# A change to a kernel

A Trainium2 kernel in raw Bass. Each change is traced through the code before it is run; then its result is given, and at the end why.

## The inputs

From the reference program:

~~~python
D_MODEL = 1024
BATCH = 1
SEQ = 512
DEPTH = 1
HEAD_DIM = 64
MIX_WIDTH = D_MODEL
ATTN_WIDTH = MIX_WIDTH // 2
ATTN_Q_HEADS = ATTN_WIDTH // HEAD_DIM
ATTN_KV_HEADS = 2
KV_WIDTH = ATTN_KV_HEADS * HEAD_DIM
WINDOW = 128
ATTN_BLOCK = 128
RWKV_WIDTH = MIX_WIDTH // 4
RWKV_HEADS = RWKV_WIDTH // HEAD_DIM
DECAY_LORA = 64
ICLR_LORA = 64
RWKV_LN_EPS = 64e-5
GLA_VAL_WIDTH = MIX_WIDTH // 4
GLA_HEADS = 4
GLA_VAL_DIM = GLA_VAL_WIDTH // GLA_HEADS
GLA_KEY_WIDTH = GLA_VAL_WIDTH // 2
GLA_KEY_DIM = GLA_KEY_WIDTH // GLA_HEADS
GLA_GATE_LORA = 16
GLA_GATE_NORMALIZER = 16.0
GLA_CHUNK = 64
IN_SPLITS = (ATTN_WIDTH, KV_WIDTH, KV_WIDTH, ATTN_WIDTH,
             3 * RWKV_WIDTH, RWKV_WIDTH,
             GLA_KEY_WIDTH, GLA_KEY_WIDTH, GLA_VAL_WIDTH, GLA_VAL_WIDTH)
IN_WIDTH = 2 * ATTN_WIDTH + 2 * KV_WIDTH + 4 * RWKV_WIDTH + 2 * GLA_KEY_WIDTH + 2 * GLA_VAL_WIDTH
NORM_EPS = 1e-6
DEPTH_2 = 2
N_META = 16
BLOCK_Q = 128
ROPE_THETA = 10000.0
RMS_EPS = 1e-6
def setup_inputs(seed=0):
    out = dict(first_inputs(seed))
    for name, value in second_inputs(seed + 1).items():
        if name != "x":
            out[name + "_2"] = value
    return out
def setup_inputs(seed=0):
    import zlib
    import numpy as np
    out = dict(_drawn_inputs(seed))
    spreads = {}
    factors = {'attn_sinks': 4.357,
     'rwkv_mu_w': 8.0,
     'rwkv_a0': 4.001,
     'rwkv_k_k': 5.165,
     'rwkv_k_a': 2.887,
     'rwkv_ln_w': 3.394,
     'rwkv_ln_b': 4.687,
     'gla_gk_b': 3.448,
     'gla_norm_w': 3.373,
     'da_lambda_q1_2': 8.0,
     'da_subln_2': 3.265,
     'dsa_norm_2': 4.327,
     'dsa_idx_k_norm_2': 5.623,
     'ffn_norm_2': 2.877,
     'ffn_conv_b_2': 2.923}
    for name, (base, spread) in spreads.items():
        noise = np.random.default_rng([zlib.crc32(name.encode()), seed]).standard_normal(out[name].shape)
        drawn = base * np.exp(spread * noise) if base else spread * noise
        out[name] = __import__('jax').numpy.asarray(drawn.astype(out[name].dtype))
    for name, factor in factors.items():
        out[name] = (out[name] * factor).astype(out[name].dtype)
    return out
~~~

## The kernel

This version passes the check below. Parts that the changes do not touch are left out, as marked.

~~~python
import math
from contextlib import ExitStack
import numpy as np
from concourse import mybir
P = 128
D = 1024
KT = D // P
T1 = 512
META = 16
T2 = T1 + META
HALF = T2 // 2
KEEP = META - 4
# ... lines 13 to 18 left out
SPLIT = 2
# ... lines 20 to 33 left out
N_ADA = 16
N_QUADS = 3
N_GATE = 8
N_IN1 = 25
# ... lines 38 to 42 left out
S_IN1 = N_ADA
# ... lines 44 to 55 left out
def build(nc, ins, out_t):
# ... lines 57 to 63 left out
    def sb(name, shape, dt=F32):
        return ctx.enter_context(nc.sbuf_tensor(name, shape, dt))
    def sem(name):
        return ctx.enter_context(nc.semaphore(name))
    class Steps:
        def __init__(self, eng, counter):
            self.eng, self.counter, self.n = eng, counter, 0
        def did(self, ins):
            ins.then_inc(self.counter, 1)
            self.n += 1
            return ins
        def settle(self):
            self.eng.wait_ge(self.counter, self.n)
        def link(self, ins):
            self.did(ins)
            self.settle()
    psum = ctx.enter_context(nc.psum_tensor("banks", [P, 8, 512], F32))
    h = sb("h", [P, KT, T2])
    cols = sb("cols", [P, NCOL])
    ident = sb("ident", [P, P])
# ... lines 84 to 87 left out
    rs = sb("rs", [P, T2])
# ... lines 89 to 100 left out
    ARENA = 31040
    arena = first.enter_context(nc.sbuf_tensor("arena", [P, ARENA], F32))
    ring = first.enter_context(nc.sbuf_tensor("ring", [P, RING, KT * P], F32))
    hn_raw = first.enter_context(nc.sbuf_tensor("hn_raw", [P, KT * (T2 + 1)], F32))
# ... lines 105 to 107 left out
    class Carve:
        def __init__(self, base, size):
            self.base, self.size, self.at = base, size, 0
        def take(self, *dims):
            n = int(np.prod(dims))
            v = self.base[:, self.at:self.at + n]
            self.at += n
            assert self.at <= self.size, (self.at, self.size)
            names = "abcd"[:len(dims)]
            if len(dims) == 1:
                return v
            return v.rearrange("p (" + " ".join(names) + ") -> p " + " ".join(names), **dict(zip(names[:-1], dims[:-1])))
    def col(name, i=0, n=1):
        a = COL[name][0] + i
        return cols[:, a:a + n]
# ... lines 123 to 125 left out
    rgate = c1.take(2, T1)
    ggate = c1.take(2, T1)
    mix_at = c1.at
    mix = c1.take(8, T1)
# ... lines 130 to 133 left out
    zb = c1.take(6, T1 + 1)
    c1.take(10)
    sg = c1.take(2, T1)
    asig = c1.take(2, T1)
    front = c1.at
    gq = c1.take(T1)
    gk = c1.take(T1)
    gv = c1.take(2, T1)
# ... lines 142 to 144 left out
    att_at = c1.at
# ... lines 146 to 151 left out
    tail_at = c1.at
# ... lines 153 to 155 left out
    gk1_w = arena[:, c1.at:c1.at + KT * 32].rearrange("p (k m) -> p k m", k=KT)
    dmix = c1.take(T1)
    cond = c1.take(D)
    gate_w = c1.take(D)
    loraM = gate_w.rearrange("p (k m) -> p k m", k=KT)
    h1_tail_at = c1.at
    c1.take(4, T1)
# ... lines 163 to 182 stand in the diff
    r_tok = cr.take(16, 4, 64)
    r_x = cr.take(16, 2, 64)
# ... lines 185 to 203 stand in the diff
    ck = Carve(hn_raw, KT * (T2 + 1))
    r_t = ck.take(16, 64)
# ... lines 206 to 209 left out
    y1_buf = Carve(arena[:, front:ARENA], ARENA - front).take(KT, T1)
# ... lines 211 to 219 left out
    class Overlay:
        def __init__(self):
            self.at = 0
        def take(self, name, at, dims):
            if at > self.at:
                rounded.enter_context(nc.sbuf_tensor("ahead_of_" + name, [P, at - self.at], F32))
            self.at = at + int(np.prod(dims))
            return rounded.enter_context(nc.sbuf_tensor(name, [P, *dims], F32R))
# ... lines 228 to 259 left out
    cb.at = ARENA2 - 8 * 2 * T2 - 5 * 1024
# ... lines 261 to 286 left out
    heads_out.enter_context(nc.sbuf_tensor("ahead_of_o_lo", [P, 2 * T2], F32))
    o_lo = heads_out.enter_context(nc.sbuf_tensor("o_lo", [P, KT, T2], F32R))
    heads_out.enter_context(nc.sbuf_tensor("ahead_of_o_hi", [P, ARENA2 - 8 * 2 * T2 - 10 * T2], F32))
# ... lines 290 to 292 left out
    third.enter_context(nc.sbuf_tensor("tables_again", [P, 2 * T2], F32))
# ... lines 294 to 322 left out
    S = {n: sem(n) for n in names}
    block = ctx.enter_context(nc.Block())
    def bank(b, n=T1):
        return psum[:, b, 0:n]
# ... lines 327 to 333 left out
    def pair(g, parts=P):
# ... lines 335 to 344 left out
    ITEMS = 31
    ALONE = 17
# ... lines 347 to 369 left out
    def r_bank(i, b):
        return psum[:, 4 * i + b, :]
# ... lines 372 to 378 left out
        return 2 + 2 * (c - 1) + i + 1
    def g_e(lv):
# ... lines 381 to 387 stand in the diff
        return v.rearrange("p (n a w) -> p n a w", a=2, w=1 << lv)[:, :, late, :]
    TILES = [(n, min(P, T2 - n * P)) for n in range(5)]
# ... lines 390 to 437 left out
        hd, n = DA_UNITS[v]
# ... lines 439 to 480 left out
        mm = nc.tensor.matmul
# ... lines 482 to 488 left out
        def both(g, w, x, j, k, first, last, parts=ALL):
# ... lines 490 to 500 left out
        def project(s0, groups, v, free, after=None, parts=ALL, between=None, parts_of=None, pair_of=lambda g: g):
# ... lines 502 to 787 left out
        project(S_DA, range(3, N_DA), 2, da_free, da_after, between=da_between, pair_of=da_pair)
# ... lines 789 to 864 left out
        project(S_DSA, range(N_DSA), 4, dsa_free, dsa_after, between=index_scores, parts_of=dsa_parts, pair_of=dsa_pair)
# ... lines 866 to 966 left out
        A = nc.scalar.activation
# ... lines 968 to 1159 left out
        st.link(A(k_inv, k_inv, ACT.Ln, bias=eps_col))
        A(k_inv, k_inv, ACT.Exp, scale=-0.5).then_inc(S["once_act"], 1)
# ... lines 1162 to 1198 left out
    def weight_low(ve, n):
        ve.wait_ge(S["w_hi_done"], n - S_SPLIT + 1)
        nc.vector.tensor_tensor(ring_lo(n), ring_slot(n), ring_hi(n).bitcast(F32), ALU.subtract).then_inc(S["w_split_d"], 1)
    def vector_block2(ve, st):
        V = nc.vector
# ... lines 1204 to 1469 left out
        st.did(V.scalar_tensor_tensor(out=cosT, in0=cosT, scalar=-0.125, in1=rs[:, :], op0=ALU.mult, op1=ALU.mult))
        st.link(V.scalar_tensor_tensor(out=sinT, in0=sinT, scalar=-0.125, in1=rs[:, :], op0=ALU.mult, op1=ALU.mult))
# ... lines 1472 to 1492 left out
        V.scalar_tensor_tensor(out=k_inv, in0=bank(6), scalar=1.0 / P, in1=k_rs, op0=ALU.mult, op1=ALU.mult).then_inc(S["once_dve"], 1)
# ... lines 1494 to 1536 left out
        taken = 0
# ... lines 1538 to 1569 left out
        last = KT - 1
# ... lines 1571 to 1587 left out
    def _(sp):
        sp.dma_start(c_col, ins["c_col"]).then_inc(S["c_in"], 16)
        sp.dma_start(ident[:, :], ins["ident"]).then_inc(S["ident_in"], 16)
        for k, half in ((0, "x_in"), (4, "x_in_2")):
            sp.dma_start(h[:, k:k + 4, META:T2], ins["xT"][:, k:k + 4, :]).then_inc(S[half], 16)
        sp.dma_start(cols[:, :], ins["columns"]).then_inc(S["params_in"], 16)
        sp.dma_start(loraW, ins["weights"][S_IN1].rearrange("p (k m) -> p k m", k=KT)).then_inc(S["lora_in"], 16)
        sp.dma_start(gk1_w, ins["gk1"]).then_inc(S["lora_in"], 16)
        for r in range(RING):
            sp.dma_start(ring[:, r, :], ins["weights"][r]).then_inc(w_loaded[r], 16)
        def refill(n):
            if n < S_IN1 + RING1:
                sp.wait_ge(S["slot_used"], n - RING + 1)
            elif n >= S_SPLIT + RING1:
                sp.wait_ge(*split_of(n - RING1))
            sp.dma_start(ring_slot(n), ins["weights"][n]).then_inc(ring_loaded(n)[0], 16)
        for n in range(RING, S_IN1):
            refill(n)
        for n in range(S_SPLIT, S_IN1 + 6):
# ... lines 1607 to 1614 stand in the diff
                          (reset64[:, :], "reset64"), (reset128[:, :], "reset128")):
# ... lines 1616 to 1626 stand in the diff
                m = 4 * ((i - 8) % 2 if i < 10 else (i - 10) % 4) + r
                dst = (qi_sb if i < 10 else qs if i < 14 else kz)[:, m // 2, :]
                for half, src in enumerate((rope_t(i, 0), rope_t(i, 3))):
                    at = 64 * (m % 2) + 32 * half
                    t = LATER if i < 10 else slice(0, T2)
                    sp.dma_start(dst[at:at + 32, t], src[32 * r:32 * r + 32, t]).then_inc(scattered[i % 2], 16)
        for i in range(8, 18):
            dsa_scatter(i)
        def store(a, k, end):
            sp.wait_ge(S["final_done"], KT * a + end)
            sp.dma_start(out_t[:, k:end, END[a].start - META:END[a].stop - META], h[:, k:end, END[a]]).then_inc(S["out_stored"], 16)
# ... lines 1638 to 1640 left out
        sp.wait_ge(S["out_stored"], 16 * 6)
    @block.tensor
    def _(pe):
        mm = nc.tensor.matmul
# ... lines 1645 to 1715 left out
        def in1(item, g, between=None):
            w = split_slot(S_IN1 + g)
            free_bank(item)
            for k in range(KT):
                if g == 1:
                    pe.wait_ge(S["hn_ready"], k + 1)
                last = three(in_bank(item), w, k, h1_hi(k), h1_lo(k), k == 0, k == KT - 1)
                if k == KT - 1:
                    last.then_inc(S["slot_used"], 1)
                if between:
                    between(k)
# ... lines 1727 to 1743 left out
        def s1_scores(u):
            n, g = units[u]
            lo = max(0, n - 1) * P
            w = (n + 1) * P - lo
            if u >= 2:
                pe.wait_ge(S["s1_soft"], u - 1)
            else:
                pe.wait_ge(S["in1_evac"], ALONE)
            for s in range(2):
                r = slice(64 * s, 64 * s + 64)
                last = mm(psum[:, 2 * (u % 2) + s, 0:w], q1[r, g, n * P:(n + 1) * P], k1[r, lo:lo + w], start=True, stop=True)
            last.then_inc(S["s1_scores"], 1)
# ... lines 1756 to 1766 left out
        def s1_values(u):
            n, g = units[u]
            blocks = 2 if n else 1
            pe.wait_ge(S["s1_pt"], u + 1)
            if u == 0:
                pe.wait_ge(S["v1_tok"], 1)
            if u >= 1:
                pe.wait_ge(S["s1_out"], u)
            for b in range(blocks):
                for s in range(2):
                    r = slice(64 * s, 64 * s + 64)
                    last = mm(psum[r, 7, 0:P], v1tok[:, max(0, n - 1) + b, r],
                              pt1[:, u % 2, (s * blocks + b) * P:(s * blocks + b + 1) * P], start=b == 0, stop=b == blocks - 1)
            last.then_inc(S["s1_pv"], 1)
        def s1_step(u):
            s1_transposes(u)
            if u + 1 < 16:
# ... lines 1784 to 1797 stand in the diff
            return last
        def spread_columns(out, src):
            for n in range(4):
                for s in range(2):
# ... lines 1802 to 1830 stand in the diff
            if c >= 2:
                pe.wait_ge(S["g_ost"], c - 1)
            t = slice(c * P, (c + 1) * P)
            for j in range(2):
                o = psum[:, c % 2, j * P:(j + 1) * P]
                if c:
                    mm(o, g_s[:, c - 1, j * P:(j + 1) * P], g_qe[:, t], start=True, stop=False)
                for q in range(2):
# ... lines 1839 to 1872 stand in the diff
        last.then_inc(S["r_sums"], 1)
        for j in range(2):
            pe.wait_ge(S["g_osq"], j + 1)
            column_sums(psum[:, 6 + j, 0:8], g_o_sq(j)).then_inc(S["g_osum"], 1)
# ... lines 1877 to 1887 left out
        pe.wait_ge(S["r_inputs"], 6)
# ... lines 1889 to 1936 left out
        for lv in range(6):
# ... lines 1938 to 2008 left out
        for g in range(N_OUT):
# ... lines 2010 to 2014 left out
            last.then_inc(S["slot_used"], 1)
# ... lines 2016 to 2022 left out
        mm(bank(1), ones[:, :], hn1[:, KT - 1, 0:T1], start=False, stop=True).then_inc(S["norm_sum"], 1)
        tensor_block2(pe)
    @block.gpsimd
    def _(pool):
        g = nc.gpsimd
        g.memset(zb[:, :, 0:1], 0.0).then_inc(S["zeroed"], 1)
        def g_distance(lv):
# ... lines 2030 to 2032 left out
            g.tensor_tensor(g_half(e, lv, 1), b[:, :, 1 << lv:2 << lv], edge, ALU.subtract)
# ... lines 2034 to 2048 stand in the diff
                if lv == 1:
# ... lines 2050 to 2058 left out
    def _(act):
        A = nc.scalar.activation
        st = Steps(act, S["act_step"])
# ... lines 2062 to 2064 left out
        A(c_pad[:, :, 0:1], c_col.rearrange("p (k o) -> p k o", o=1), ACT.Silu).then_inc(S["c_silu"], 1)
# ... lines 2066 to 2081 left out
        def take(item):
            if item == 1:
                act.wait_ge(S["slot_used"], S_SPLIT)
            elif item < 8 and item != 0:
                act.wait_ge(S["slot_used"], S_IN1 + item)
            elif item == 0:
                act.wait_ge(S["lora_done"], 1)
            elif item < 13:
                act.wait_ge(S["lora_done"], 2 + item - 8)
            else:
                act.wait_ge(S["slot_used"], S_IN1 + item - 6 + 1)
            return in_bank(item)
# ... lines 2094 to 2131 left out
        A(v1tok, psum[:, 7, 0:512].rearrange("p (a b) -> p a b", a=4), ACT.Copy).then_inc(S["v1_tok"], 1)
        def s1_exp(u):
            n, g = divmod(u, 4)
            w = 256 if n else P
            act.wait_ge(S["s1_soft"], u + 1)
# ... lines 2137 to 2141 left out
        def s1_copy(u):
            n, g = divmod(u, 4)
            w = 4 * P if n else 2 * P
            act.wait_ge(S["s1_trans"], u + 1)
# ... lines 2146 to 2153 stand in the diff
            take(ALONE + j)
            evac(dst, ALONE + j, scale=f).then_inc(done, 1)
        def g_power(lv):
            act.wait_ge(S["g_diff"], lv + 1)
            A(g_e(lv), g_e(lv), ACT.Exp, scale=1.0 / 16).then_inc(S["g_exp"], 1)
# ... lines 2159 to 2204 stand in the diff
        act.wait_ge(S["g_ost"], 4)
        for j in range(2):
            A(g_o_sq(j), g_o[:, j, :], ACT.Square).then_inc(S["g_osq"], 1)
# ... lines 2208 to 2210 left out
        def r_tokens(k):
            act.wait_ge(S["r_tokps"], k + 1)
            m = 2 * TURNS[k]
            A(r_tok[:, m:m + 2, :, :], psum[:, 4 * (k % 2) + 3, :].rearrange("p (u q m) -> p u q m", u=2, q=4), ACT.Copy).then_inc(S["r_toksb"], 1)
        def r_copy(dst, i, b, **kw):
            return A(items(dst, i), r_bank(i, b).rearrange("p (u m) -> p u m", u=8), ACT.Copy, **kw)
        for lv in range(6):
# ... lines 2218 to 2270 left out
    def _(ve):
        V = nc.vector
        st = Steps(ve, S["dve_step"])
# ... lines 2274 to 2319 left out
        def h1_low(k):
# ... lines 2321 to 2323 left out
            else:
                ve.wait_ge(S["slot_used"], S_SPLIT)
            V.tensor_tensor(h1_lo(k), h1[:, k, 1:T1 + 1], h1_hi(k).bitcast(F32), ALU.subtract).then_inc(S["hn_ready"], 1)
# ... lines 2327 to 2338 left out
        weight_low(ve, S_SPLIT)
        for k in range(4, KT):
            h1_low(k)
# ... lines 2342 to 2348 stand in the diff
        def gate_sum(j):
            ve.wait_ge(S["c_silu"], 2)
            ve.wait_ge(S["gate_in"], 16 * (j + 1))
            if j:
                ve.wait_ge(S["gate_used"], j)
            V.tensor_tensor_reduce(out=gate_w, in0=gate_w, in1=cond, scale=1.0, scalar=0.0,
# ... lines 2355 to 2367 stand in the diff
            w = 256 if n else P
            o = 24 + 8 * (u % 2)
            ve.wait_ge(S["s1_scores"], u + 1)
            if u >= 2:
                ve.wait_ge(S["s1_trans"], u - 1)
            for s in range(2):
                st.did(V.tensor_tensor_reduce(out=p1[:, u % 2, s, 0:w], in0=psum[:, 2 * (u % 2) + s, 0:w],
# ... lines 2375 to 2380 left out
            V.tensor_scalar(small[:, o + 2:o + 4], small[:, o:o + 2], -1.0, None, ALU.mult).then_inc(S["s1_soft"], 1)
# ... lines 2382 to 2390 left out
        def s1_gate(u):
            n, g = divmod(u, 4)
            t = slice(n * P, (n + 1) * P)
            ve.wait_ge(S["s1_pv"], u + 1)
            V.tensor_tensor(mix[:, g, t], psum[:, 7, 0:P], agate[:, g, t], ALU.mult).then_inc(S["s1_out"], 1)
        s1_max(0)
# ... lines 2397 to 2421 stand in the diff
            ve.wait_ge(S["g_exp"], lv + 1 if lv < 3 else lv + 3)
            V.tensor_tensor(g_ql[:, lv % 2, :].rearrange("p (n w) -> p n w", w=1 << lv), g_half(gq, lv, 1), g_half(g_e(lv), lv, 1), ALU.mult)
            V.tensor_tensor(g_kl[:, lv % 2, :], gk, g_e(lv), ALU.mult).then_inc(S["g_lvl"], 1)
        def g_take(lv):
            if lv == 0:
# ... lines 2427 to 2433 stand in the diff
                    at = g_at[:, hd:hd + 2, :].rearrange("p h (n a w) -> p h n a w", a=2, w=1 << lv)[:, :, :, 1, :]
                    shape = [P, 2, T1 // 2]
                    V.copy_predicated(at, glamask[:, lv:lv + 1, :].to_broadcast(shape).rearrange("p h (n w) -> p h n w", w=1 << lv),
                                      psum[:, b:b + 2, 0:T1 // 2].rearrange("p h (n w) -> p h n w", w=1 << lv)).then_inc(S["g_taken"], 1)
                else:
                    for h in (hd, hd + 1):
                        last = V.copy_predicated(g_at[:, h, :].rearrange("p (c m) -> p c m", c=4), diagmask[:, :].rearrange("p (a m) -> p a m", a=1).to_broadcast([P, 4, P]),
                                                 psum[:, b + h - hd, :].rearrange("p (c m) -> p c m", c=4))
                    last.then_inc(S["g_taken"], 1)
        zr, zk, zv = (zb[:, 2 * q:2 * q + 2, 1:T1 + 1] for q in range(3))
        def g_state():
            ve.wait_ge(S["g_sd"], 1)
            for c, at in enumerate(G_STATE_AT):
                st.did(V.tensor_tensor(g_s[:, c, :], psum[:, at[0], at[1]:at[1] + 256], gblock[:, :], ALU.mult))
            st.settle()
# ... lines 2449 to 2501 stand in the diff
        masks = rmask[:, 0:256].rearrange("p (a m) -> p a m", a=1).to_broadcast([P, 2, 256])
        def masked(b):
            ve.wait_ge(S["r_prod"], b + 1)
            V.tensor_tensor(r_pr[:, 2 * b:2 * b + 2].rearrange("p u q m -> p u (q m)"), psum[:, b, :].rearrange("p (u m) -> p u m", u=2),
                            masks, ALU.mult).then_inc(S["r_masked"], 1)
        def first_level(i):
            ve.wait_ge(S["r_masked"], 4 * i + 4)
            V.tensor_tensor(items(r_n[:, 0], i), items(r_pr, i)[:, :, 0, :], lvlmask[:, 0:1, :].to_broadcast([P, 8, 64]), ALU.mult).then_inc(S["r_n0"], 1)
# ... lines 2510 to 2526 stand in the diff
        first_level(1)
        for i in range(2):
# ... lines 2529 to 2531 left out
            V.tensor_tensor(items(r_x, i)[:, :, 0, :], r_bank(i, 0).rearrange("p (u m) -> p u m", u=8), eye64(8), ALU.add).then_inc(S["x_upd"], 1)
        for lv in range(1, 5):
            for i in range(2):
                for b in range(2):
# ... lines 2536 to 2538 left out
                    V.tensor_tensor(x, x, r_bank(i, 1 + b).rearrange("p (u a m) -> p u a m", u=4, a=2), ALU.add).then_inc(S["x_upd"], 1)
        for i in range(2):
            ve.wait_ge(S["r_xps"], 16 + i + 1)
            x = items(r_x, i)[:, :, 1, :]
            V.tensor_tensor(x, x, r_bank(i, 1).rearrange("p (u m) -> p u m", u=8), ALU.add).then_inc(S["x_upd"], 1)
# ... lines 2544 to 2565 left out
        def out_low(j):
            k = MIX_ORDER[j]
            ve.wait_ge(S["x_hi"], KT + j + 1)
            V.tensor_tensor(mix_lo(k), mix[:, k, :], mix_hi(k).bitcast(F32), ALU.subtract).then_inc(S["hn_ready"], 1)
        for i in range(2):
            ve.wait_ge(S["r_norm_pe"], i + 1)
            V.scalar_tensor_tensor(out=sg[:, i, :], in0=r_bank(i, 1), scalar=-1.0 / 64, in1=sg[:, i, :], op0=ALU.mult, op1=ALU.add).then_inc(S["r_norm_dve"], 1)
        out_low(0)
        out_low(1)
        for i in range(2):
            ve.wait_ge(S["r_norm_pe"], i + 3)
            V.tensor_scalar(r_cols[:, 16 + 8 * i:24 + 8 * i], r_bank(i, 3)[:, 0:8], 1.0 / 64, 64e-5, ALU.mult, ALU.add).then_inc(S["r_norm_dve"], 1)
        out_low(2)
        out_low(3)
        for i in range(2):
            ve.wait_ge(S["r_norm_act"], i + 3)
            V.reciprocal(r_cols[:, 16 + 8 * i:24 + 8 * i], r_cols[:, 16 + 8 * i:24 + 8 * i]).then_inc(S["r_norm_dve"], 1)
        out_low(4)
# ... lines 2584 to 2592 stand in the diff
            ve.wait_ge(S["norm_sq"], KT + g + 1)
            if g > 1:
                ve.wait_ge(S["y_sum"], g - 1)
            V.tensor_tensor(hn1[:, 0, 0:T1], hn1[:, 0, 0:T1], hn1[:, g, 0:T1], ALU.add).then_inc(S["y_sum"], 1)
        for g in range(N_OUT - SPLIT):
            if g > 1:
                add_squares(g - 1)
            weight_low(ve, S_OUT1 + g + SPLIT)
# ... lines 2601 to 2604 left out
        ve.wait_ge(S["gate_used"], N_GATE)
        st.link(V.tensor_tensor(ada[:, 16:24], ada[:, 16:24], col("ada_b", 16, 8), ALU.add))
        st.link(V.tensor_tensor(small[:, 16:24], ada[:, 16:24], col("norm_post", 0, 8), ALU.mult))
        V.tensor_tensor(stat2[:, 0:2], col("lam_q", 0, 2), col("lam_k", 0, 2), ALU.mult).then_inc(S["once_dve"], 1)
# ... lines 2609 to 2612 left out
def _groups(w):
    k, m = w.shape
    return w.reshape(k // P, P, m // P, P).transpose(2, 1, 0, 3).reshape(m // P, P, k)
# ... lines 2616 to 2629 left out
def _layout(a):
# ... lines 2631 to 2634 left out
    aq, ak, av, ag, rkv, rg, gq, gk, gv, gg = np.split(w_in, cut[:-1], axis=1)
# ... lines 2636 to 2649 left out
    ada_order = np.array([[2 * q, 2 * q + 1, 8 + 2 * q, 9 + 2 * q] for q in range(N_QUADS)] + [[6, 14, 7, 15]]).reshape(-1)
    streams = [
# ... lines 2652 to 2658 stand in the diff
        _groups(mixed_up(up[0])), _down(down[0]),
        _groups(np.concatenate([ki, swapped(ki, 1)], axis=1)), _groups(_rope_split(qi, 8)),
        _groups(_rope_split(dq, 16)), _groups(_rope_split(dk, 16)), _groups(dv),
        _groups(one["dsa_w_o_2"]),
        _groups(mixed_up(up[1])), _down(down[1]),
    ]
    weights = np.concatenate(streams, axis=0)
    assert weights.shape[0] == N_SLOTS, (weights.shape, N_SLOTS)
# ... lines 2667 to 2704 left out
def _constants():
# ... lines 2706 to 2722 left out
    for n in range(7):
        s = 1 << n
        late = q.reshape(-1, 2, s)[:, 1, :].reshape(1, -1)
# ... lines 2726 to 2739 left out
def kernel(**inputs):
# ... lines 2741 to 2744 left out
    ins = {k[3:]: nc.dram_tensor(k, v.shape, mybir.dt.from_np(v.dtype), kind="ExternalInput").ap() for k, v in arrays.items()}
# ... lines 2746 to 2750 left out
~~~

## The check

Each version is built for the chip and then run in the instruction-level simulator with its race detector on. The run must end, and the outputs must be finite and agree with the reference within bounds. A version can fail by a data race, a semaphore race, a deadlock, NaN or inf, wrong values, a read of memory that it has not written, or a refusal by the build. The simulator fills memory that was never written with NaN and refuses most reads of bytes that still belong to an earlier tile. The race detector takes semaphore waits and drains, with what follows from them, as order. Queue order serves between TensorE's matmuls and transposes, except in the row-tile case below; on another engine it does not order a compute instruction's write after an earlier compute instruction's read, whatever the distance. It also counts as data races, when nothing orders them, two engines on one PSUM bank and 32-partition quadrant, reads included; two matmuls from different row tiles of one tiling mode into one bank and quadrant; and two Pool instructions in which different Q7 cores both read or both write the same 16 partitions, the cores being counted from each operand's start partition. A wait on an engine's compute instruction covers its earlier compute instructions. Most reads of SBUF or PSUM bytes last written under another tensor's name are refused, padding included.

## Change 1, to the kernel above

~~~diff
--- before.py
+++ after.py
@@ -163,20 +163,21 @@
     cg = Carve(arena[:, att_at:ARENA], ARENA - att_at)
     g_b = norm_tmp[:, 0:T1]
     g_d = cg.take(2, T1)
+    g_sq = g_d
     g_ql = cg.take(2, T1 // 2)
-    g_sq = cg.take(2, T1)
+    g_kl = cg.take(2, T1)
+    g_qe = cg.take(T1)
+    g_vt = cg.take(4, 256)
+    g_kd = arena[:, att_at + cg.at:att_at + cg.at + T1]
+    g_s = cg.take(3, 256)
+    g_kt = cg.take(4, P)
     g_cols = cg.take(16)
-    g_kl = cg.take(2, T1)
-    g_vt = cg.take(4, 256)
-    g_kt = cg.take(4, P)
-    g_s = cg.take(3, 256)
-    g_qe = cg.take(T1)
+    assert att_at + cg.at <= tail_at
+    cg.at = tail_at - att_at
+    g_at = cg.take(4, T1)
     g_es = cg.take(2, T1)
     g_end = att_at - front + cg.at
-    ch = Carve(hn_raw, KT * (T2 + 1))
-    g_at = ch.take(4, T1)
-    g_kd = ch.take(T1)
-    g_o = ch.take(2, T1)
+    g_o = arena[:, front:front + 2 * T1].rearrange("p (j t) -> p j t", j=2)
     cr = Carve(arena[:, front:ARENA], ARENA - front)
     r_pr = cr.take(16, 4, 64)
     r_tok_at = cr.at
@@ -185,19 +186,22 @@
     r_n = cr.take(2, 16, 64)
     cr.at = max(cr.at, g_end)
     r_e_flat = cr.take(3 * 2 * T1)
-    r_kk = cr.take(2, T1)
     r_el = cr.take(16)
     r_cols = cr.take(32)
+    assert front + cr.at <= h1_tail_at
+    cr.at = max(cr.at, h1_tail_at - front)
+    r_zs = cr.take(2, T1)
+    r_kk = gv
     r_e = r_e_flat.rearrange("p (e i t) -> p e i t", e=3, i=2)
     r_zr = r_e_flat[:, 0:4 * T1].rearrange("p (q m t) -> p m q t", q=2, m=16)
     r_z2 = r_e_flat[:, 4 * T1:6 * T1].rearrange("p (m t) -> p m t", m=16)
-    r_z1 = r_kk.rearrange("p i t -> p (i t)").rearrange("p (m t) -> p m t", m=16)
+    r_z1 = r_zs.rearrange("p i t -> p (i t)").rearrange("p (m t) -> p m t", m=16)
     E_DEC, E_UP, E_DOWN = 0, 1, 2
     agate_flat = agate.rearrange("p k t -> p (k t)")
     r_b = agate_flat[:, 0:2 * T1].rearrange("p (i t) -> p i t", i=2)
     r_bon = agate_flat[:, 2 * T1:4 * T1].rearrange("p (i t) -> p i t", i=2)
     r_dec = sg
-    r_sq = mix[:, 4:6, :]
+    r_sq = r_bon
     r_mt = r_n[:, 0, :, :]
     r_s = r_n[:, 1, :, :]
     r_t1 = r_x[:, :, 0, :]
@@ -381,7 +385,9 @@
         return (low, glow, gz, g_es[:, 0, :], g_es[:, 1, :], low, glow)[lv]
     def y1(g):
         return y1_buf[:, g, :]
-    G_STATE_AT = ((7, 0), (7, 256), (4, 0))
+    G_STATE_AT = ((7, 0), (7, 256), (6, 0))
+    BESIDE = 64
+    G_SCORES_AT = (67, 73, 78, 83, 88, 93, 98, 103)
     def g_o_sq(j):
         return g_sq[:, j, :]
     def g_half(v, lv, late):
@@ -1607,8 +1613,16 @@
             refill(n)
         sp.dma_start(lora2, ins["lora2"]).then_inc(S["c_in"], 16)
         sp.dma_start(alibi, ins["alibi"]).then_inc(S["tables_in"], 16)
+        def gate_tile(j):
+            if j:
+                sp.wait_ge(S["gate_used"], j)
+            else:
+                sp.wait_ge(S["lora_done"], 1)
+            sp.dma_start(gate_w, ins["gate_w"][j]).then_inc(S["gate_in"], 16)
         for n in range(S_IN1 + 6, S_IN1 + 10):
             refill(n)
+            if n > S_IN1 + 6:
+                gate_tile(n - S_IN1 - 7)
         sp.dma_start(h[:, :, 0:META], ins["metaT"]).then_inc(S["meta_in"], 16)
         for dst, name in ((bones, "bones"), (causalf[:, :], "causalf"), (rmask[:, :], "rmask"),
                           (lvlmask[:, :, :], "lvlmask"), (glamask[:, :, :], "glamask"), (diagmask[:, :], "diagmask"), (gblock[:, :], "gblock"),
@@ -1616,11 +1630,8 @@
             sp.dma_start(dst, ins[name]).then_inc(S["consts_in"], 16)
         for n in range(S_IN1 + 10, S_DA):
             refill(n)
-            j = n - S_IN1 - 19
-            if 0 <= j < N_GATE:
-                if j:
-                    sp.wait_ge(S["gate_used"], j)
-                sp.dma_start(gate_w, ins["gate_w"][j]).then_inc(S["gate_in"], 16)
+            if n - S_IN1 - 7 < N_GATE:
+                gate_tile(n - S_IN1 - 7)
         def dsa_scatter(i):
             sp.wait_ge(S["rope_done"], i + 1)
             for r in range(4):
@@ -1784,14 +1795,6 @@
                 s1_scores(u + 1)
             if u >= 1:
                 s1_values(u - 1)
-        for g in range(11, N_IN1):
-            def between(k, at=8 * (g - 11)):
-                if at + k == 0:
-                    s1_scores(0)
-                if (at + k) % 7 == 6:
-                    s1_step((at + k) // 7)
-            in1(g + 6, g, between=between)
-        s1_values(15)
         def column_sums(out, src):
             for n in range(4):
                 last = mm(out[:, 2 * n:2 * n + 2], src[:, n * P:(n + 1) * P], bones[:, 0:P:64], start=True, stop=True)
@@ -1802,29 +1805,22 @@
                     last = mm(out[64 * s:64 * s + 64, n * P:(n + 1) * P], src[:, 2 * n + s:2 * n + s + 1].to_broadcast([P, 64]), ident[:, :],
                               start=True, stop=True)
             return last
-        def g_scores(lv):
+        def g_scores(lv, pair):
             if lv < 7:
                 pe.wait_ge(S["g_lvl"], lv + 1)
-            if lv == 1:
-                pe.wait_ge(S["g_trc"], 3)
-                pe.wait_ge(S["g_sc"], 1)
-            elif lv:
-                pe.wait_ge(S["g_taken"], 2 * (lv - 1))
-            if lv == 2:
-                pe.wait_ge(S["r_pointwise"], 1)
-                for i in range(2):
-                    last = column_sums(psum[:, 2, 256 + 8 * i:264 + 8 * i], r_sq[:, i, :])
-                last.then_inc(S["r_sums"], 1)
+            if lv == 0:
+                pe.wait_ge(S["s1_soft"], 16)
+            else:
+                pe.wait_ge(S["g_taken"], 2 * (lv - 1) + pair + 1)
             for c in range(4):
                 t = slice(c * P, (c + 1) * P)
-                for hd in range(4):
+                for hd in (2 * pair, 2 * pair + 1):
                     r = slice(32 * hd, 32 * hd + 32)
-                    b = 4 * (lv % 2) + hd
                     if lv < 7:
                         o = slice(c * 64, (c + 1) * 64)
-                        last = mm(psum[:, b, o], g_kl[r, lv % 2, t], g_ql[r, lv % 2, o], start=True, stop=True)
+                        last = mm(psum[:, hd, o], g_kl[r, lv % 2, t], g_ql[r, lv % 2, o], start=True, stop=True)
                     else:
-                        last = mm(psum[:, b, t], gk[r, t], gq[r, t], start=True, stop=True)
+                        last = mm(psum[:, hd, t], gk[r, t], gq[r, t], start=True, stop=True)
                     if c == 3:
                         last.then_inc(S["g_score"], 1)
         def g_outputs(c):
@@ -1839,34 +1835,64 @@
                     e = j * P + 64 * q
                     last = mm(o[64 * q:64 * q + 64], g_vt[:, c, e:e + 64], g_at[:, 2 * j + q, t], start=c == 0, stop=True)
             last.then_inc(S["g_ops"], 1)
-        pe.wait_ge(S["in1_evac"], ITEMS)
-        pe.wait_ge(S["s1_out"], 16)
-        for j in range(2):
+        def g_values_turned(j):
+            pe.wait_ge(S["in1_evac"], ALONE + 8)
+            pe.wait_ge(S["s1_pt"], 16)
+            pe.wait_ge(S["s1_out"], 16)
             for c in range(4):
-                last = nc.tensor.transpose(psum[:, 4 + j, c * P:(c + 1) * P], gv[:, j, c * P:(c + 1) * P], ident[:, :])
+                last = nc.tensor.transpose(psum[:, 6 + j, c * P:(c + 1) * P], gv[:, j, c * P:(c + 1) * P], ident[:, :])
             last.then_inc(S["g_tr"], 1)
-        g_scores(0)
-        pe.wait_ge(S["g_qk"], 1)
-        for c in range(3):
-            last = nc.tensor.transpose(psum[:, 6, c * P:(c + 1) * P], g_kd[:, c * P:(c + 1) * P], ident[:, :])
-        last.then_inc(S["g_tr"], 1)
-        pe.wait_ge(S["g_trc"], 3)
-        for c, at in enumerate(G_STATE_AT):
-            last = mm(psum[:, at[0], at[1]:at[1] + 256], g_kt[:, c, :], g_vt[:, c, :], start=True, stop=True)
-        last.then_inc(S["g_sd"], 1)
-        for lv in range(1, 8):
-            g_scores(lv)
-        pe.wait_ge(S["g_taken"], 14)
-        pe.wait_ge(S["r_inputs"], 4)
-        for i in range(2):
-            last = spread_columns(bank(2 + i), r_cols[:, 8 * i:8 * i + 8])
-        last.then_inc(S["r_sums"], 1)
+        def g_keys_turned():
+            pe.wait_ge(S["g_qk"], 1)
+            pe.wait_ge(S["g_trc"], 1)
+            for c in range(3):
+                last = nc.tensor.transpose(psum[:, 6, c * P:(c + 1) * P], g_kd[:, c * P:(c + 1) * P], ident[:, :])
+            last.then_inc(S["g_tr"], 1)
+        def g_states():
+            pe.wait_ge(S["g_trc"], 3)
+            for c, at in enumerate(G_STATE_AT):
+                last = mm(psum[:, at[0], at[1]:at[1] + 256], g_kt[:, c, :], g_vt[:, c, :], start=True, stop=True)
+            last.then_inc(S["g_sd"], 1)
+        def key_norms():
+            pe.wait_ge(S["g_sc"], 1)
+            pe.wait_ge(S["r_pointwise"], 1)
+            for i in range(2):
+                last = column_sums(psum[:, 6, 8 * i:8 * i + 8], r_sq[:, i, :])
+            last.then_inc(S["r_sums"], 1)
+        def key_norms_spread():
+            pe.wait_ge(S["r_inputs"], 4)
+            for i in range(2):
+                last = spread_columns(bank(6 + i), r_cols[:, 8 * i:8 * i + 8])
+            last.then_inc(S["r_sums"], 1)
+        def beside(p):
+            if p == 0:
+                s1_scores(0)
+            if p < BESIDE and p % 4 == 3:
+                s1_step(p // 4)
+            if p == 66:
+                s1_values(15)
+            if p in (68, 69):
+                g_values_turned(p - 68)
+            if p == 71:
+                g_keys_turned()
+            if p == 75:
+                g_states()
+            if p == 81:
+                key_norms()
+            if p == 92:
+                key_norms_spread()
+            for pair in range(2):
+                if p - pair in G_SCORES_AT:
+                    g_scores(G_SCORES_AT.index(p - pair), pair)
+        for g in range(11, N_IN1):
+            def between(k, at=8 * (g - 11)):
+                beside(at + k)
+            in1(g + 6, g, between=between)
         pe.wait_ge(S["g_taken"], 16)
         pe.wait_ge(S["g_qk"], 2)
-        g_outputs(0)
-        g_outputs(1)
-        g_outputs(2)
-        g_outputs(3)
+        for c in range(4):
+            g_outputs(c)
+        pe.wait_ge(S["in1_evac"], ITEMS)
         pe.wait_ge(S["r_inputs"], 5)
         for i in range(2):
             last = mm(bank(4 + i), bones, r_bon[:, i, :], start=True, stop=True)
@@ -2034,15 +2060,12 @@
             g.tensor_tensor(g_half(e, lv, 0), edge, b[:, :, 0:1 << lv], ALU.subtract).then_inc(S["g_diff"], 1)
         pool.wait_ge(S["g_cum"], 1)
         pool.wait_ge(S["lora_done"], 6)
-        for lv in range(3):
+        for lv in range(5):
             g_distance(lv)
-        pool.wait_ge(S["slot_used"], S_IN1 + N_IN1)
+        pool.wait_ge(S["s1_soft"], 16)
         g.memset(g_at, 0.0).then_inc(S["g_zero"], 1)
-        pool.wait_ge(S["s1_out"], 16)
-        pool.wait_ge(S["s1_pv"], 16)
-        for lv in range(3, 7):
-            if lv >= 5:
-                pool.wait_ge(S["g_lvl"], lv - 4)
+        for lv in range(5, 7):
+            pool.wait_ge(S["g_lvl"], lv - 4)
             g_distance(lv)
         for lv in range(1, 6):
             for i in range(2):
@@ -2146,8 +2169,8 @@
             if u >= 2:
                 act.wait_ge(S["s1_pv"], u - 1)
             A(pt1[:, u % 2, 0:w], psum[:, 6, 0:w], ACT.Copy).then_inc(S["s1_pt"], 1)
-        LATE = ([(zb[:, j, 1:T1 + 1], 1.0) for j in range(6)] + [(gq, 32.0 ** -0.5), (gk, 1.0)] + [(gv[:, j, :], 1.0) for j in range(2)]
-                + [(rgate[:, j, :], 1.0) for j in range(2)] + [(ggate[:, j, :], 1.0) for j in range(2)])
+        LATE = ([(zb[:, j, 1:T1 + 1], 1.0) for j in range(4)] + [(gq, 32.0 ** -0.5), (gk, 1.0)] + [(gv[:, j, :], 1.0) for j in range(2)]
+                + [(zb[:, j, 1:T1 + 1], 1.0) for j in range(4, 6)] + [(rgate[:, j, :], 1.0) for j in range(2)] + [(ggate[:, j, :], 1.0) for j in range(2)])
         def late(j):
             dst, f = LATE[j]
             ahead(11 + j)
@@ -2159,46 +2182,51 @@
         taken = 0
         s1_exp(0)
         for u in range(16):
-            while 8 * taken + 7 <= 7 * u + 6 and taken < 14:
+            while 8 * taken + 7 <= 4 * u + 3:
                 late(taken)
                 taken += 1
             s1_copy(u)
             if u + 1 < 16:
                 s1_exp(u + 1)
-            if 8 <= u < 11:
+            if 8 <= u < 13:
                 g_power(u - 8)
-        while taken < 14:
-            late(taken)
-            taken += 1
         act.wait_ge(S["g_cum"], 2)
         A(g_d[:, 1, :], g_d[:, 1, :], ACT.Exp, scale=1.0 / 16).then_inc(S["g_exp"], 1)
         A(g_d[:, 0, :], g_b, ACT.Exp, scale=1.0 / 16).then_inc(S["g_exp"], 1)
         for j in range(2):
             act.wait_ge(S["g_tr"], j + 1)
-            A(g_vt[:, :, j * P:(j + 1) * P], psum[:, 4 + j, 0:512].rearrange("p (c m) -> p c m", c=4), ACT.Copy).then_inc(S["g_trc"], 1)
+            A(g_vt[:, :, j * P:(j + 1) * P], psum[:, 6 + j, 0:512].rearrange("p (c m) -> p c m", c=4), ACT.Copy).then_inc(S["g_trc"], 1)
+        late(8)
         act.wait_ge(S["g_tr"], 3)
         A(g_kt[:, 0:3, :], psum[:, 6, 0:384].rearrange("p (c m) -> p c m", c=3), ACT.Copy).then_inc(S["g_trc"], 1)
-        for lv in range(3, 7):
+        for lv in range(5, 7):
             g_power(lv)
         zk = zb[:, 2:4, 1:T1 + 1]
+        act.wait_ge(S["s1_out"], 16)
         for i in range(2):
             A(r_kk[:, i, :], zk[:, i, :], ACT.Copy, scale=col("k_k", i))
         for i in range(2):
             last = A(r_sq[:, i, :], zk[:, i, :], ACT.Square, scale=col("k_k", i))
         last.then_inc(S["r_pointwise"], 1)
         A(r_dec, sg, ACT.Copy, scale=-math.exp(-0.5)).then_inc(S["r_pointwise"], 1)
+        late(9)
         act.wait_ge(S["r_inputs"], 1)
         A(r_e[:, E_DOWN], r_b, ACT.Exp, scale=-1.0)
         A(r_e[:, E_UP], r_b, ACT.Exp).then_inc(S["r_pointwise"], 1)
+        late(10)
+        act.wait_ge(S["r_sums"], 1)
         for i in range(2):
             last = A(r_bon[:, i, :], asig[:, i, :], ACT.Identity, scale=col("k_a", i), bias=small[:, 40 + i:41 + i])
         last.then_inc(S["r_pointwise"], 1)
-        A(rgate, rgate, ACT.Silu)
-        A(ggate, ggate, ACT.Silu)
         act.wait_ge(S["r_inputs"], 2)
         A(r_cols[:, 0:16], r_cols[:, 0:16], ACT.Sqrt).then_inc(S["r_pointwise"], 1)
         act.wait_ge(S["r_inputs"], 3)
         A(r_e[:, E_DEC], r_dec, ACT.Exp).then_inc(S["r_pointwise"], 1)
+        for j in range(11, 14):
+            late(j)
+        act.wait_ge(S["in1_evac"], ITEMS)
+        A(rgate, rgate, ACT.Silu)
+        A(ggate, ggate, ACT.Silu)
         for c in range(4):
             act.wait_ge(S["g_ops"], c + 1)
             A(g_o[:, 0:2, c * P:(c + 1) * P], psum[:, c % 2, 0:2 * P].rearrange("p (j t) -> p j t", j=2), ACT.Copy).then_inc(S["g_ost"], 1)
@@ -2342,7 +2370,7 @@
         weight_low(ve, S_SPLIT + 1)
         ve.wait_ge(S["zeroed"], 1)
         def token_mix(j):
-            ve.wait_ge(S["in1_evac"], ALONE + 1 + j)
+            ve.wait_ge(S["in1_evac"], ALONE + 1 + (j if j < 4 else j + 4))
             st.link(V.tensor_tensor(dmix, zb[:, j, 0:T1], zb[:, j, 1:T1 + 1], ALU.subtract))
             st.link(V.scalar_tensor_tensor(out=zb[:, j, 1:T1 + 1], in0=dmix, scalar=col("mu_rkv", j), in1=zb[:, j, 1:T1 + 1],
                                            op0=ALU.mult, op1=ALU.add))
@@ -2355,13 +2383,17 @@
                                    op0=ALU.mult, op1=ALU.add, accum_out=ada[:, N_ADA + j:N_ADA + j + 1]).then_inc(S["gate_used"], 1)
         for g in range(1, 7):
             weight_low(ve, S_IN1 + g + SPLIT)
+            if g >= 3:
+                gate_sum(g - 3)
         ve.wait_ge(S["in1_evac"], 13)
         V.scalar_tensor_tensor(out=norm_tmp[:, 0:T1], in0=gz, scalar=-1.0, in1=gz, op0=ALU.mult, op1=ALU.min).then_inc(S["g_absz"], 1)
         weight_low(ve, S_IN1 + 7 + SPLIT)
+        gate_sum(4)
         ve.wait_ge(S["g_ln"], 1)
         st.link(V.scalar_tensor_tensor(out=gz, in0=gz, scalar=0.0, in1=norm_tmp[:, 0:T1], op0=ALU.min, op1=ALU.subtract))
         for g in range(8, 11):
             weight_low(ve, S_IN1 + g + SPLIT)
+            gate_sum(g - 3)
         ve.wait_ge(S["tables_in"], 16)
         def s1_max(u):
             n, g = divmod(u, 4)
@@ -2397,25 +2429,20 @@
         split = 0
         for u in range(16):
             s1_normalise(u)
-            while 8 * split + 7 <= 7 * u + 6 and split < 14:
+            while 8 * split + 7 <= 4 * u + 3:
                 weight_low(ve, S_IN1 + 11 + split + SPLIT)
                 split += 1
             if u + 1 < 16:
                 s1_max(u + 1)
             if u >= 1:
                 s1_gate(u - 1)
-            if 2 <= u < 8:
-                token_mix(u - 2)
-            elif u >= 8:
-                gate_sum(u - 8)
-            if u == 3:
+            if u in (3, 5, 7, 9):
+                token_mix((u - 3) // 2)
+            if u == 4:
                 ve.wait_ge(S["consts_in"], 16 * 9)
                 V.tensor_tensor_scan(g_b, reset128[:, :], gz, 0.0, ALU.mult, ALU.add).then_inc(S["g_cum"], 1)
-        s1_gate(15)
-        ve.wait_ge(S["in1_evac"], ITEMS)
-        ve.wait_ge(S["s1_out"], 16)
-        ve.wait_ge(S["s1_pv"], 16)
         ve.wait_ge(S["g_cum"], 1)
+        ve.wait_ge(S["s1_scores"], 16)
         b128 = g_b.rearrange("p (n w) -> p n w", w=P)
         V.tensor_tensor(g_d[:, 1, :].rearrange("p (n w) -> p n w", w=P), b128[:, :, P - 1:P].to_broadcast([P, 4, P]), b128, ALU.subtract).then_inc(S["g_cum"], 1)
         def g_level(lv):
@@ -2427,7 +2454,7 @@
                 ve.wait_ge(S["g_zero"], 1)
             for hd in range(0, 4, 2):
                 ve.wait_ge(S["g_score"], 4 * lv + hd + 2)
-                b = 4 * (lv % 2) + hd
+                b = hd
                 if lv:
                     ve.wait_ge(S["g_taken"], 2 * (lv - 1) + hd // 2 + 1)
                 if lv < 7:
@@ -2449,53 +2476,64 @@
             st.link(V.scalar_tensor_tensor(out=g_s[:, 1, :], in0=g_s[:, 0, :], scalar=g_d[:, 0, 2 * P - 1:2 * P], in1=g_s[:, 1, :], op0=ALU.mult, op1=ALU.add))
             V.scalar_tensor_tensor(out=g_s[:, 2, :], in0=g_s[:, 1, :], scalar=g_d[:, 0, 3 * P - 1:3 * P], in1=g_s[:, 2, :],
                                    op0=ALU.mult, op1=ALU.add).then_inc(S["g_sc"], 1)
+        def beside_low(j):
+            weight_low(ve, S_IN1 + 11 + j + SPLIT)
         g_level(0)
-        ve.wait_ge(S["g_exp"], 4)
+        s1_gate(15)
+        g_level(1)
+        ve.wait_ge(S["g_exp"], 6)
         V.tensor_tensor(g_kd, gk, g_d[:, 1, :], ALU.mult).then_inc(S["g_qk"], 1)
-        g_level(1)
-        ve.wait_ge(S["g_exp"], 5)
+        g_take(0)
+        g_level(2)
+        ve.wait_ge(S["g_exp"], 7)
         V.tensor_tensor(g_qe, gq, g_d[:, 0, :], ALU.mult).then_inc(S["g_qk"], 1)
         V.tensor_scalar(small[:, 40:42], col("k_a", 0, 2), -1.0, 1.0, ALU.mult, ALU.add)
-        g_take(0)
+        beside_low(8)
+        g_take(1)
+        g_level(3)
         g_state()
-        g_level(2)
         ve.wait_ge(S["r_pointwise"], 2)
         for i in range(2):
             last = V.tensor_tensor_scan(r_b[:, i, :], reset64[:, :], r_dec[:, i, :], 0.0, ALU.mult, ALU.add)
         last.then_inc(S["r_inputs"], 1)
-        g_take(1)
-        g_level(3)
-        ve.wait_ge(S["r_sums"], 1)
-        ve.wait_ge(S["g_score"], 4 * 2 + 4)
-        V.tensor_copy(r_cols[:, 0:16], psum[:, 2, 256:272]).then_inc(S["r_inputs"], 1)
+        beside_low(9)
         g_take(2)
         g_level(4)
+        ve.wait_ge(S["r_sums"], 1)
+        V.tensor_copy(r_cols[:, 0:16], psum[:, 6, 0:16]).then_inc(S["r_inputs"], 1)
         ve.wait_ge(S["r_inputs"], 1)
         V.tensor_tensor(r_dec, r_b, r_dec, ALU.subtract).then_inc(S["r_inputs"], 1)
+        token_mix(4)
         g_take(3)
         g_level(5)
-        g_take(4)
-        g_level(6)
-        g_take(5)
+        beside_low(10)
         ve.wait_ge(S["r_pointwise"], 5)
         st.link(V.tensor_scalar(r_cols[:, 0:16], r_cols[:, 0:16], 1e-12, None, ALU.max))
         V.reciprocal(r_cols[:, 0:16], r_cols[:, 0:16]).then_inc(S["r_inputs"], 1)
-        g_take(6)
+        g_take(4)
+        g_level(6)
+        token_mix(5)
+        beside_low(11)
+        g_take(5)
         st.did(V.tensor_tensor(zk, zk, r_bon, ALU.mult))
         st.did(V.tensor_copy(r_el.rearrange("p (i c o) -> p i c o", i=2, o=1), r_e[:, E_UP].rearrange("p i (c t) -> p i c t", c=8)[:, :, :, 63:64]))
-        g_take(7)
+        ve.wait_ge(S["r_sums"], 2)
+        st.did(V.tensor_tensor(r_kk, r_kk, psum[:, 6:8, :], ALU.mult))
+        g_take(6)
+        beside_low(12)
         st.settle()
         for i in range(2):
             last = V.scalar_tensor_tensor(out=r_bon[:, i, :], in0=zr[:, i, :], scalar=col("r_k", i), in1=zk[:, i, :], op0=ALU.mult, op1=ALU.mult)
         last.then_inc(S["r_inputs"], 1)
+        g_take(7)
         st.did(V.tensor_tensor(r_e[:, E_UP], zr, r_e[:, E_UP], ALU.mult))
-        ve.wait_ge(S["r_sums"], 2)
-        st.link(V.tensor_tensor(r_kk, r_kk, psum[:, 2:4, :], ALU.mult))
         ve.wait_ge(S["r_pointwise"], 6)
         st.did(V.tensor_tensor(r_e[:, E_DEC], r_kk, r_e[:, E_DEC], ALU.mult))
         st.settle()
         st.link(V.tensor_tensor(r_kk, r_kk, asig, ALU.mult))
-        st.link(V.tensor_tensor(r_kk, r_kk, r_e[:, E_DOWN], ALU.mult))
+        beside_low(13)
+        ve.wait_ge(S["in1_evac"], ITEMS)
+        st.link(V.tensor_tensor(r_zs, r_kk, r_e[:, E_DOWN], ALU.mult))
         V.tensor_tensor(r_e[:, E_DOWN], zk, r_e[:, E_DOWN], ALU.mult).then_inc(S["r_inputs"], 1)
         ve.wait_ge(S["r_sums"], 3)
         V.tensor_tensor(mix[:, 4:6, :], psum[:, 4:6, :], zv, ALU.mult).then_inc(S["r_inputs"], 1)
@@ -2510,17 +2548,15 @@
         for j in range(2):
             ve.wait_ge(S["g_osum"], j + 1)
             V.tensor_scalar(g_cols[:, 8 * j:8 * j + 8], psum[:, 6 + j, 0:8], 1.0 / 64, 1e-5, ALU.mult, ALU.add).then_inc(S["g_ovar"], 1)
-        masked(0)
-        masked(1)
         for j in range(2):
             ve.wait_ge(S["g_osq"], 2 + j + 1)
             V.reciprocal(g_cols[:, 8 * j:8 * j + 8], g_cols[:, 8 * j:8 * j + 8]).then_inc(S["g_ovar"], 1)
-        masked(2)
-        masked(3)
         for j in range(2):
             ve.wait_ge(S["g_osum"], 2 + j + 1)
             st.link(V.scalar_tensor_tensor(out=g_kl[:, j, :], in0=bank(6 + j), scalar=col("gla_norm"), in1=g_o[:, j, :], op0=ALU.mult, op1=ALU.mult))
             V.tensor_tensor(mix[:, 6 + j, :], g_kl[:, j, :], ggate[:, j, :], ALU.mult).then_inc(S["g_done"], 1)
+        for b in range(4):
+            masked(b)
         first_level(0)
         for b in range(4, 8):
             masked(b)
@@ -2584,9 +2620,9 @@
         out_low(5)
         for i in range(2):
             ve.wait_ge(S["r_norm_pe"], i + 5)
-            st.link(V.scalar_tensor_tensor(out=r_kk[:, i, :], in0=sg[:, i, :], scalar=col("ln_w", i), in1=r_bank(i, 0), op0=ALU.mult, op1=ALU.mult))
-            st.link(V.scalar_tensor_tensor(out=r_kk[:, i, :], in0=r_kk[:, i, :], scalar=col("ln_b", i), in1=mix[:, 4 + i, :], op0=ALU.add, op1=ALU.add))
-            V.tensor_tensor(mix[:, 4 + i, :], r_kk[:, i, :], rgate[:, i, :], ALU.mult).then_inc(S["r_done"], 1)
+            st.link(V.scalar_tensor_tensor(out=r_zs[:, i, :], in0=sg[:, i, :], scalar=col("ln_w", i), in1=r_bank(i, 0), op0=ALU.mult, op1=ALU.mult))
+            st.link(V.scalar_tensor_tensor(out=r_zs[:, i, :], in0=r_zs[:, i, :], scalar=col("ln_b", i), in1=mix[:, 4 + i, :], op0=ALU.add, op1=ALU.add))
+            V.tensor_tensor(mix[:, 4 + i, :], r_zs[:, i, :], rgate[:, i, :], ALU.mult).then_inc(S["r_done"], 1)
         out_low(6)
         out_low(7)
         def add_squares(g):
@@ -2652,7 +2688,7 @@
         _groups(one["ada_w"][:, 0:2 * D])[ada_order[:4 * N_QUADS]],
         one["ada_w"].T.reshape(-1, P, D)[ada_order[4 * N_QUADS:]],
         _groups(lora1), _groups(by_pair(aq)), _groups(ak), _groups(av), _groups(by_pair(ag)),
-        _groups(rkv), _groups(gq), _groups(gk), _groups(gv), _groups(rg), _groups(gg),
+        _groups(rkv[:, :512]), _groups(gq), _groups(gk), _groups(gv), _groups(rkv[:, 512:]), _groups(rg), _groups(gg),
         _groups(w_out),
         _groups(_rope_split(qkv[:, :1024], 16)), _groups(_rope_split(qkv[:, 1024:2048], 16)), _groups(qkv[:, 2048:]),
         _groups(one["da_w_o_2"]),
~~~

### Trace

1. The hunks, in order.
 - Buffers: `g_sq` aliases `g_d`. `g_kd` lies over `g_s`. `g_at` and `g_es` start at `tail_at`. `g_o` moves to `front`. `r_kk` becomes `gv`, `r_sq` becomes `r_bon`, and a new `r_zs` sits at `h1_tail_at`. `r_e_flat` is followed by a new assert.
 - `G_STATE_AT` moves from bank 4 to bank 6, and a `G_SCORES_AT` schedule is added.
 - SP: gate tiles are issued earlier, under `gate_used` and `lora_done`.
 - PE: GLA scores (banks 0-3), transposes (6, 7), states and key norms move inside the in1 loop.
 - Pool: five distances come first, then the `g_at` memset after `s1_soft` 16.
 - ACT: `LATE` is reordered, and late(8..13) interleave with the r work.
 - DVE: `token_mix` thresholds change, `gate_sum` moves earlier, token_mix(4) and (5) move late, and rkv columns are permuted in the weights.
 - The final normalisation uses `r_zs`.

2. LATE order against weights. The groups are now rkv[:512] (4), gq, gk, gv (2), rkv[512:] (2), rg, gg. `LATE` lists zb 0-3, gq, gk, gv0, gv1, zb 4-5, rgate, ggate. `token_mix(j)` waits for `ALONE + 1 + j + 4` = 26 at j = 4, which is item 25, late(8), zb[4]. The orders match.

3. Banks 0-3. Does g_scores(0, pair 0) at p = 67 overwrite scores still being read? `pe.wait_ge(S["s1_soft"], 16)` follows DVE's last score reads in `s1_max(15)`, and level lv waits for `g_taken` 2(lv-1)+pair+1 of the same pair. At lv = 1, pair 1 that is 2, at lv = 7, pair 0 it is 13. Each pair's bank is taken before reuse.
 Different head row groups write different banks `hd`, so no two row tiles share one. This closes.

4. Banks 6 and 7. `g_values_turned` waits for `s1_pt` 16 (bank 6 copied out by ACT) and `s1_out` 16 (bank 7 read by DVE). Key transposes wait for `g_trc` 1, so bank 6 was read. States wait for `g_trc` 3. Key norms wait for `g_sc` 1, after g_s was taken from 6 and 7. The spread waits for `r_inputs` 4, past the copy of `psum[:, 6, 0:16]`. Each step has its wait.

5. `g_kd` over `g_s`. The transposes read g_kd and raise `g_tr` 3. ACT reaches `g_trc` 3, PE raises `g_sd`, and `g_state` waits for `g_sd` 1 before writing. The overlay is closed by that chain.

6. `r_kk = gv`, written by ACT after `s1_out` 16. The gv readers are the transposes. ACT has waited for `g_tr` 3, a later PE increment than both value transposes. This holds.
 `r_sq = r_bon`: ACT waits for `r_sums` 1 before rewriting r_bon, so PE has read it.

7. `r_zs` at `h1_tail_at` is written after `in1_evac` ITEMS, so the in1 matmuls are finished.

8. Late token mixes use `dmix`. Where does it lie now? The printed lines take dmix 512, cond 1024 and gate_w 1024, then `h1_tail_at = c1.at`. So dmix starts at exactly h1_tail_at - 2560 and ends at h1_tail_at - 2048.
 `r_e_flat` has 3·1024 = 3072 words and is followed by 16 + 32 words, and `assert front + cr.at <= h1_tail_at`. With its start called R, R ≤ h1_tail_at - 3120. dmix therefore starts at least 560 words after R and ends at least 1072 after it, past E_DEC's 1024 words.

9. Could r_e lie wholly below dmix? That needs R + 3072 ≤ h1_tail_at - 2560. `g_end` includes g_at and g_es, so R ≥ tail_at + 3072, and the condition needs tail_at ≤ h1_tail_at - 8704. The `c1.take(4, T1)` after h1_tail_at limits h1_tail_at to 31040 - 2048 = 28992, so tail_at would have to be at most 20288.
 Printed takes below tail_at: rgate and ggate 2048, mix 4096, zb 3078 + 10, sg and asig 2048, gq, gk and gv 2048, together 13328. The new assert makes att_at to tail_at at least 1024 + 512 + 1024 + 512 + 1024 + 768 + 512 + 16 = 5392. Sum: 18720.
 Only 1568 words remain. `agate` needs at least 2048 (r_b and r_bon are cut from it) and cannot alias mix, because r_bon would destroy outputs that mix holds. Its declaration is left out, and so are those of gz and glow. If agate is in the arena, as its neighbours are, tail_at ≥ 20768 and the overlap is forced.

10. A second bound. The `cr` takes r_pr 4096, r_tok 4096, r_x 2048 and r_n 2048 come before R. If nothing in the omitted line rewinds `cr`, R ≥ front + 12288, with front ≥ 11280, so R ≥ 23568 and r_e ends at 26640 or later. dmix starts at 26432 at most. That alone gives an overlap, with no need to place agate.

11. Which lines touch the shared bytes, and what orders them? ACT: `act.wait_ge(S["r_inputs"], 1)`, then `A(r_e[:, E_DOWN]...)`, `A(r_e[:, E_UP]...)` with `r_pointwise` reaching 3. Later it writes E_DEC after `r_inputs` 3. DVE: the scan gives `r_inputs` 1, then beside_low(9), g_take(2), g_level(4), the copy (`r_inputs` 2), the subtract (`r_inputs` 3), then `token_mix(4)`, whose first instruction writes dmix. Its wait is `in1_evac` 26, raised by late(8), which ACT issues before late(9) and before the r_e writes.

12. Does another DVE wait cover those ACT writes? `r_sums` 1 comes from key_norms, which needs `g_sc` 1 and, of ACT's `r_pointwise`, only 1. `g_score` 12 comes from PE at p = 79. Late(10), the first late after E_UP, drains item 27, which starts only at p = 80. `ve.wait_ge(S["r_pointwise"], 5)` stands after token_mix(4). So DVE's dmix write and ACT's E_UP write are unordered, and so are dmix and E_DEC after `r_inputs` 3. The two engines are independent processors synchronised only by semaphores, per the Trainium skill's architecture overview.

13. token_mix(5) comes after `r_pointwise` 5, so it overwrites finished E_UP values before `r_el` and the zr product read them. That would also give wrong values, but only after the race of step 11. In the old order all six mixes ran in units 2..7, before any r_e write.

14. The remaining place is gate_w. The last gate_sum(7) precedes the s1 loop, so r_e over gate_w or cond is written long after those reads on DVE, and ACT's waits follow from DVE's.

15. Weighing: the bank handovers and the g_kd, r_kk and r_sq overlays close. The dmix/r_e overlap is derived from printed sizes, with only the places of agate and of one `cr` line unseen. Its first effect is an unordered write pair between DVE and ACT, met before the wrong values of step 13. The forecast is a data race.

Verdict before the run: it fails with a data race (chance of passing: 14 in 100).

### Result

The version failed with a data race.

~~~text
RaceCondition: Single-core race (core 0)
WRITE(arena) without proper synchronization with prior op WRITE(arena) which is Activation instruction #155, but this WRITE is only synchronized with Activation instructions through #152.
Prior Instruction I-14999 : ACT Activation out=[dt.float32@arena_set+26768:[[31040, 128], [1, 1024]]] in=[dt.float32@arena_set+128:[[31040, 128], [1, 1024]], 0, 1, 0] func=ActivationFunctionType.Exp  update:S[r_pointwise]++1
Current Instruction I-17133 : DVE TensorTensor wait:S[in1_evac]>=26 out=[dt.float32@arena_set+26384:[[31040, 128], [1, 512]]] in=[dt.float32@arena_set+10372:[[31040, 128], [1, 512]], dt.float32@arena_set+10373:[[31040, 128], [1, 512]]] op=AluOpType.subtract  update:S[dve_step]++1
~~~

## Trying a fix

Steps 8, 11 and 12 found this: token_mix(4), waiting only for in1_evac 26, writes dmix at 26384 to 26895, while ACT's E_UP write starts at 26768. Step 13 covers token_mix(5). Both mixes must precede the scan that raises r_inputs 1, the gate before every r_e write.

~~~diff
--- before.py
+++ after.py
@@ -2494,4 +2494,6 @@
         g_state()
         ve.wait_ge(S["r_pointwise"], 2)
+        token_mix(4)
+        token_mix(5)
         for i in range(2):
             last = V.tensor_tensor_scan(r_b[:, i, :], reset64[:, :], r_dec[:, i, :], 0.0, ALU.mult, ALU.add)
@@ -2504,5 +2506,4 @@
         ve.wait_ge(S["r_inputs"], 1)
         V.tensor_tensor(r_dec, r_b, r_dec, ALU.subtract).then_inc(S["r_inputs"], 1)
-        token_mix(4)
         g_take(3)
         g_level(5)
@@ -2513,5 +2514,4 @@
         g_take(4)
         g_level(6)
-        token_mix(5)
         beside_low(11)
         g_take(5)
~~~

ACT waits for r_inputs 1 before its first r_e write, and that increment now follows both settled uses of dmix. The new wait for in1_evac 27 needs late(9) and PE through p = 78; levels 0 to 2 and four g_taken increments are already issued, and late(9) precedes ACT's wait for r_inputs, so no printed cycle forms. The main risk is a hidden overlap, such as g_kl under r_tok, in the later RWKV stages. Chance of passing: 62 in 100.

The patched version passed the check.

The run confirms that the overlap no longer races; it was not run on a chip. It does not prove either move alone. The patch cures the fault: both mixes are settled before `r_inputs` 1. "Both mixes must precede the scan" is too strong, since a scratch outside `r_e_flat` that is free then would serve too. Given up is the overlap of the scan with `late(9)`, as DVE now waits for `in1_evac` 27 first.

## Why change 1 failed

The deciding rule is in the check's text: only waits and drains, with what follows from them, order two engines. The architecture page of the Trainium skill calls unsynchronised access to the same memory a real hazard, so a chip could get wrong values (not run). Before the change, ACT's wait on `r_inputs` 1 stood between the six mixes and every write of `r_e`.

The trace in hindsight. Steps 8, 11 and 12 decided it and hold. Recounted with the message, `zb` starts at 8320, `front` is 13456, and R is 25744, exactly `front` + 12288. Steps 10 and 15 are wrong that a `cr` line is unseen: every line from `r_pr` to `r_e_flat` is printed, in the listing or in the diff, and none rewinds `cr`, so step 10's bound on R needs no such condition. `agate` lies in the arena at 128, which settles step 9's. `h1_tail_at` is 28944, within the 28992 bound, and `dmix` starts 640 words after R, consistent with "at least 560". Step 9 rested partly on the left-out place of `agate`, and step 15 said so. The second fault of step 13 follows from the code but no run showed it, and the patched version no longer has it.

To carry over. When work that uses a scratch moves in a kernel with hand-placed overlays, compare the scratch's word range with every buffer now live there, and for each pair of conflicting uses on two engines find the wait that orders them, in the order that the values need. An assert on the end of a region does not protect buffers inside it.
